# A change to a kernel

A Trainium2 kernel in Tile for eight cores. Each change is traced through the code before it is run; then its result is given, and at the end why.

## The inputs

From the reference program:

~~~python
D_MODEL = 1024
BATCH = 1
SEQ = 512
DEPTH = 1
HEAD_DIM = 64
DILATED_GROUPS = ((128, 1), (512, 4), (2048, 16))
N_DIL = len(DILATED_GROUPS)
HEADS_PER_GROUP = 8
N_ATTN_HEADS = N_DIL * HEADS_PER_GROUP
ATTN_WIDTH = N_ATTN_HEADS * HEAD_DIM
ATTN_OUT_WIDTH = HEADS_PER_GROUP * HEAD_DIM
ATTN_BLOCK = 128
N_REL_BUCKETS = 32
REL_MAX_DISTANCE = 2048
D_INNER = 2 * D_MODEL
SSM_HEAD_DIM = 64
N_SSM_HEADS = D_INNER // SSM_HEAD_DIM
N_SSM_GROUPS = 4
HEADS_PER_SSM_GROUP = N_SSM_HEADS // N_SSM_GROUPS
D_STATE = 128
CONV_WIDTH = 4
SSD_CHUNK = 128
XBC_WIDTH = D_INNER + 2 * N_SSM_GROUPS * D_STATE
N_BRANCHES = 2
D_FF = -(-8 * D_MODEL // (3 * 256)) * 256
IN_PROJ_WIDTH = 3 * ATTN_WIDTH + D_INNER + XBC_WIDTH + N_SSM_HEADS + N_BRANCHES * D_MODEL
EPS = 1e-6
kernel_name = "hybrid_dilated_attn_ssd_gated_block"
_drawn_inputs = setup_float32
def setup_float32(seed: int = 0) -> dict:
    key = jax.random.key(0)
    ks = jax.random.split(key, 20)
    f32 = jnp.float32
    nrm = lambda k, shape, scale: jax.random.normal(k, shape, f32) * scale
    dt0 = jnp.exp(jax.random.uniform(ks[5], (DEPTH, N_SSM_HEADS), f32, math.log(1e-3), math.log(1e-1)))
    return {
        "x": nrm(ks[0], (BATCH, SEQ, D_MODEL), 1.0),
        "norm1_w": 1.0 + nrm(ks[1], (DEPTH, D_MODEL), 0.02),
        "w_in": nrm(ks[2], (DEPTH, D_MODEL, IN_PROJ_WIDTH), D_MODEL ** -0.5),
        "conv_w": nrm(ks[3], (DEPTH, CONV_WIDTH, XBC_WIDTH), CONV_WIDTH ** -0.5),
        "conv_b": nrm(ks[4], (DEPTH, XBC_WIDTH), 0.02),
        "dt_bias": dt0 + jnp.log(-jnp.expm1(-dt0)),
        "a_log": jnp.log(jax.random.uniform(ks[6], (DEPTH, N_SSM_HEADS), f32, 1.0, 16.0)),
        "d_skip": 1.0 + nrm(ks[7], (DEPTH, N_SSM_HEADS), 0.1),
        "ssm_norm_w": 1.0 + nrm(ks[8], (DEPTH, D_INNER), 0.02),
        "w_attn_branch": nrm(ks[9], (DEPTH, ATTN_OUT_WIDTH, D_MODEL), ATTN_OUT_WIDTH ** -0.5),
        "w_ssm_branch": nrm(ks[10], (DEPTH, D_INNER, D_MODEL), D_INNER ** -0.5),
        "w_out": nrm(ks[11], (DEPTH, D_MODEL, D_MODEL), D_MODEL ** -0.5),
        "norm2_w": 1.0 + nrm(ks[12], (DEPTH, D_MODEL), 0.02),
        "w_ffn_in": nrm(ks[13], (DEPTH, D_MODEL, 2 * D_FF), D_MODEL ** -0.5),
        "w_ffn_out": nrm(ks[14], (DEPTH, D_FF, D_MODEL), D_FF ** -0.5),
        "rel_bias": nrm(ks[15], (N_REL_BUCKETS, N_ATTN_HEADS), 0.5),
        "final_norm_w": 1.0 + nrm(ks[16], (D_MODEL,), 0.02),
    }
def setup_float32(seed=0):
    import zlib
    import numpy as np
    out = dict(_drawn_inputs(seed))
    spreads = {}
    factors = {'norm1_w': 3.174,
     'conv_b': 3.836,
     'ssm_norm_w': 5.367,
     'norm2_w': 4.333,
     'final_norm_w': 23.35,
     'd_skip': 41.698}
    for name, (base, spread) in spreads.items():
        noise = np.random.default_rng([zlib.crc32(name.encode()), seed]).standard_normal(out[name].shape)
        drawn = base * np.exp(spread * noise) if base else spread * noise
        out[name] = __import__('jax').numpy.asarray(drawn.astype(out[name].dtype))
    for name, factor in factors.items():
        out[name] = (out[name] * factor).astype(out[name].dtype)
    return out
def setup_inputs():
    return {k: jnp.asarray(v).astype(jnp.bfloat16) for k, v in setup_float32(0).items()}
~~~

## The kernel

This version passes the check below. Lines that stand in the diff are not repeated here, as marked.

~~~python
import numpy as np
import ml_dtypes
import concourse.bass as bass
from concourse import mybir
BF = mybir.dt.bfloat16
F32 = mybir.dt.float32
ACT = mybir.ActivationFunctionType
ALU = mybir.AluOpType
AX = mybir.AxisListType
EPS = 1e-6
ALL = ("core_a", "core_b", "hbm")
NEG = -1e30
def input_shard_spec():
    return {
        "w_attn_branch": (None, None, ALL),
        "w_ssm_branch": (None, None, ALL),
        "w_out": (None, None, ALL),
        "w_ffn_out": (None, None, ALL),
    }
def _bucket(d):
    d = np.asarray(d)
    df = np.maximum(d, 1).astype(np.float32)
    large = 16 + (np.log(df / np.float32(16)) / np.float32(np.log(2048 / 16)) * np.float32(16)).astype(np.int32)
    large = np.minimum(large, 31)
    return np.where(d < 16, d, large)
EW = 640
def _consts():
    i = np.arange(128)
    ident = (i[:, None] == i[None, :])
    flip = (i[:, None] + i[None, :] == 127)
    tri = (i[:, None] <= i[None, :])
    strict = (i[:, None] > i[None, :])
    ones = np.ones((128, 128))
    c = np.concatenate([ident, flip, tri, strict, ones], axis=1).astype(np.float32)
    oh = np.zeros((33, 3, EW), np.float32)
    s = 511 - np.arange(EW)
    for g, (window, dil) in enumerate(((128, 1), (512, 4), (2048, 16))):
        ok = (s >= 0) & (s % dil == 0) & (s <= window)
        b = _bucket(np.clip(s, 0, None))
        oh[b[ok], g, np.nonzero(ok)[0]] = 1.0
        oh[32, g, ~ok] = 1.0
    return c.astype(ml_dtypes.bfloat16), oh.reshape(33, 3 * EW).astype(ml_dtypes.bfloat16)
def kernel(tc, ins, outs):
    nc = tc.nc
    G8 = [list(range(8))]
    cst_np, oh_np = _consts()
    cst_d = nc.inline_tensor(cst_np, name="kc_cst")
    oh_d = nc.inline_tensor(oh_np, name="kc_oh")
    escr = nc.dram_tensor("kc_escr", [3, EW], BF)
    pid = nc.sync.partition_id()
    grp = pid // 2
    x = ins["x"]
    w_in = ins["w_in"]
    out = outs[0]
    wk = w_in[0, :, :].rearrange("(k p) c -> p k c", p=128)
    OQ, OK_, OV, OZ, OX, ODT, OG = 0, 1536, 3072, 4608, 6656, 9728, 9760
    from contextlib import ExitStack
    es = ExitStack()
    with es:
        es.enter_context(nc.allow_non_contiguous_dma(reason="parameter columns"))
        es.enter_context(nc.allow_low_precision(reason="bf16 operands"))
        P1 = es.enter_context(tc.sbuf_pool(name="p1", bufs=1))
        PS = es.enter_context(tc.psum_pool(name="ps", bufs=1))
# ... lines 64 to 69 stand in the diff
            return P1.tile(shape, dt, name=name)
        def big(name, shape=(128, 512), dt=F32):
            return PS.tile(list(shape), dt, name=name, tag="big", bufs=5)
# ... lines 73 to 85 stand in the diff
            ks = slice(4 * h, 4 * h + 4)
            nc.sync.dma_start(out=wxs[:, ks, :], in_=wk[:, ks, bass.ds(pid * 256 + OX, 256)])
        nc.sync.dma_start(out=wbc[:, :, 0:128], in_=wk[:, :, bass.ds(grp * 128 + (OX + 2048), 128)])
        cw = sb([128, 4, 4], BF, "cw")
        cb = sb([128, 4], BF, "cb")
        cwd = ins["conv_w"]
        cbd = ins["conv_b"]
        for m in range(4):
            if m < 2:
                off = pid * 256 + 128 * m
            else:
                off = grp * 128 + (2048 + 512 * (m - 2))
            nc.sync.dma_start(out=cw[:, m, :], in_=cwd[0, :, bass.ds(off, 128)].rearrange("t p -> p t"))
            nc.sync.dma_start(out=cb[:, m:m + 1], in_=cbd[0:1, bass.ds(off, 128)].rearrange("o p -> p o"))
        nc.sync.dma_start(out=wbc[:, :, 128:256], in_=wk[:, :, bass.ds(grp * 128 + (OX + 2560), 128)])
        oh = sa([33, 3, EW], BF, "oh")
        nc.scalar.dma_start(out=oh[:], in_=oh_d[:, :].rearrange("b (g m) -> b g m", g=3))
        relc = sb([33, 3], BF, "relc")
        nc.vector.memset(relc[:], NEG)
        nc.sync.dma_start(out=relc[0:32, :], in_=ins["rel_bias"][:, :].rearrange("b (g h) -> b g h", g=3)[:, :, bass.ds(pid, 1)])
        wt = sa([128, 8, 456], BF, "wt")
        for g in range(3):
            nc.sync.dma_start(out=wt[:, :, 64 * g:64 * g + 64], in_=wk[:, :, bass.ds(pid * 64 + (OV + 512 * g), 64)])
        nc.sync.dma_start(out=wt[:, :, 192:196], in_=wk[:, :, bass.ds(pid * 4 + ODT, 4)])
        nc.sync.dma_start(out=wt[:, :, 196:452], in_=wk[:, :, bass.ds(pid * 256 + OZ, 256)])
        hp = sb([128, 3, 4], BF, "hp")
        for i, nm in enumerate(("dt_bias", "a_log", "d_skip")):
            nc.sync.dma_start(out=hp[:, i, :], in_=ins[nm][0:1, bass.ds(pid * 4, 4)].to_broadcast([128, 4]))
        wqk = sa([128, 8, 384], BF, "wqk")
        for b, base in enumerate((OQ, OQ + 512, OK_, OK_ + 512, OQ + 1024, OK_ + 1024)):
            nc.sync.dma_start(out=wqk[:, :, 64 * b:64 * b + 64], in_=wk[:, :, bass.ds(pid * 64 + base, 64)])
        nhalf = sb([128, 4], F32, "nhalf")
        nc.gpsimd.memset(nhalf[:], -0.5)
        def rsqrt(dst, src_ap, n):
            nc.gpsimd.tensor_tensor(out=dst, in0=src_ap, in1=nhalf[:, 0:n], op=ALU.pow)
        ysnd = [sb([128, 258], BF, f"ysnd{t}") for t in range(4)]
        ybuf = [sb([128, 8, 258], BF, f"ybuf{t}") for t in range(4)]
        asnd = [sb([64, 128], BF, f"asnd{t}") for t in range(4)]
        abuf = [sb([64, 8, 128], BF, f"abuf{t}") for t in range(4)]
        msnd = [sb([128, 128], BF, f"msnd{t}") for t in range(4)]
        mbuf = [sb([128, 8, 128], BF, f"mbuf{t}") for t in range(4)]
        hsnd = [sb([128, 130], BF, f"hsnd{t}") for t in range(4)]
        hbuf = [sb([128, 8, 130], BF, f"hbuf{t}") for t in range(4)]
        usnd = [sb([128, 384], BF, f"usnd{t}") for t in range(4)]
        ubuf = [sb([128, 8, 384], BF, f"ubuf{t}") for t in range(4)]
        osnd = [sb([128, 130], BF, f"osnd{t}") for t in range(4)]
        obuf = [sb([128, 8, 130], BF, f"obuf{t}") for t in range(4)]
        for t in range(4):
            nc.gpsimd.memset(usnd[t][96:128, :], 0.0)
        cc = es.enter_context(tc.collective(
            replica_groups=G8, sems=24,
            shared_outs=[b[:] for b in (*ybuf, *abuf, *mbuf, *hbuf, *ubuf, *obuf)]))
        sems = list(cc.sems)
        def allgather(dst, src):
            s = sems.pop(0)
            n = cc.remote_dma_broadcast_einops(dst[:], src[:], remote_sem=s, repeat="R p f -> S p R f")
            cc.wait_inc(s, n, acquire=[dst[:]])
# ... lines 143 to 207 stand in the diff
        zs = [sa([128, 256], BF, f"zs{c}") for c in range(4)]
        dtr = sb([128, 4, 4], F32, "dtr")
        for c in range(4):
            ps = big("pst")
            for k in range(8):
                nc.tensor.matmul(ps[:, 0:452], xT[:, k, c * 128:(c + 1) * 128], wt[:, k, 0:452], start=(k == 0), stop=(k == 7))
            nc.vector.scalar_tensor_tensor(out=dtr[:, c, :], in0=ps[:, 192:196], scalar=rs[:, c:c + 1], in1=hpf[:, 0, :], op0=ALU.mult, op1=ALU.add)
            zt = WA.tile([128, 256], F32, name="zt")
            nc.scalar.activation(out=zt[:], in_=ps[:, 196:452], func=ACT.Tanh, scale=hr[:, c:c + 1])
            nc.vector.scalar_tensor_tensor(out=zs[c][:], in0=zt[:], scalar=1.0, in1=ps[:, 196:452], op0=ALU.add, op1=ALU.mult)
            nc.scalar.activation(out=vt[c][:], in_=ps[:, 0:192], func=ACT.Copy, scale=rs[:, c:c + 1])
# ... lines 219 to 241 stand in the diff
            (nc.vector if c == 0 else nc.gpsimd).tensor_tensor(
                out=mv[c], in0=tri.unsqueeze(1).to_broadcast([128, 4, 128]),
                in1=dta[:, 4 * c:4 * c + 4].unsqueeze(2).to_broadcast([128, 4, 128]), op=ALU.mult)
# ... lines 245 to 263 stand in the diff
        nwo = sb([128, 2], BF, "nwo")
        nc.sync.dma_start(out=nwo[:], in_=ins["ssm_norm_w"][0, bass.ds(pid * 256, 256)].rearrange("(p k) -> p k", k=2))
        w2o = sb([128, 1], BF, "w2o")
        nc.sync.dma_start(out=w2o[:], in_=ins["norm2_w"][0, bass.ds(pid * 128, 128)].rearrange("(p k) -> p k", k=1))
        ws = sb([128, 16, 128], BF, "ws")
        nc.sync.dma_start(out=ws[:].rearrange("p (s k) c -> p s k c", k=2), in_=ins["w_ssm_branch"][0, :, :].rearrange("(s p k) c -> p s k c", p=128, k=2))
        wa = sb([64, 8, 128], BF, "wa")
        nc.sync.dma_start(out=wa[:], in_=ins["w_attn_branch"][0, :, :].rearrange("(s p) c -> p s c", p=64))
        wo = sb([128, 8, 128], BF, "wo")
        nc.sync.dma_start(out=wo[:], in_=ins["w_out"][0, :, :].rearrange("(s p) c -> p s c", p=128))
        xo = sb([128, 4, 128], BF, "xo")
        nc.sync.dma_start(out=xo[:], in_=x[0, :, :].rearrange("(t p) c -> p t c", p=128)[:, :, bass.ds(pid * 128, 128)])
        wf = sb([128, 8, 704], BF, "wf")
        fk = ins["w_ffn_in"][0, :, :].rearrange("(k p) c -> p k c", p=128)
        for j in range(2):
            nc.sync.dma_start(out=wf[:, :, 352 * j:352 * j + 352], in_=fk[:, :, bass.ds(pid * 352 + 2816 * j, 352)])
        wd = sb([128, 8, 3, 128], BF, "wd")
        fo = ins["w_ffn_out"][0, :, :].rearrange("(s r) c -> s r c", s=8)
        nc.sync.dma_start(out=wd[0:117, :, :, :], in_=fo[:, 0:351, :].rearrange("s (r k) c -> r s k c", k=3))
        nc.sync.dma_start(out=wd[117:118, :, 0, :], in_=fo[:, 351:352, :].rearrange("s r c -> r s c"))
        fwo = sb([128, 128], BF, "fwo")
        nc.sync.dma_start(out=fwo[:], in_=ins["final_norm_w"][bass.ds(pid * 128, 128)].unsqueeze(0).to_broadcast([128, 128]))
        nwf = sb([128, 2], F32, "nwf")
        nc.gpsimd.tensor_copy(out=nwf[:], in_=nwo[:])
        w2f = sb([128, 1], F32, "w2f")
        nc.gpsimd.tensor_copy(out=w2f[:], in_=w2o[:])
        qT = [sa([128, 512], BF, f"qT{i}") for i in range(2)]
        kT = [sa([128, 512], BF, f"kT{i}") for i in range(2)]
        for i in range(3):
            ps = big("psq")
            for k in range(8):
                nc.tensor.matmul(ps[:], wqk[:, k, 128 * i:128 * i + 128], xT[:, k, :], start=(k == 0), stop=(k == 7))
            if i == 0:
                nc.vector.scalar_tensor_tensor(out=qT[0][:], in0=ps[:], scalar=0.125, in1=rb[:], op0=ALU.mult, op1=ALU.mult)
            elif i == 1:
# ... lines 299 to 313 stand in the diff
            nc.scalar.activation(out=L[:].rearrange("p h i -> p (h i)"), in_=pss[:], func=ACT.Exp)
            pst = sm("ptr", (128, 384), BF)
            nc.tensor.transpose(pst[:, 0:128], xc[0][:, cs], ident)
            nc.tensor.transpose(pst[:, 128:256], xc[1][:, cs], ident)
            nc.tensor.transpose(pst[:, 256:384], BT[:, cs], ident)
            bt = WA.tile([128, 128], BF, name="btok")
            nc.scalar.copy(out=bt[:], in_=pst[:, 256:384])
            xdt = WA.tile([128, 4, 64], BF, name="xdt")
            nc.vector.tensor_tensor(out=xdt[:], in0=pst[:, 0:256].rearrange("p (h d) -> p h d", h=4),
                                    in1=dt[:, c, :].unsqueeze(2).to_broadcast([128, 4, 64]), op=ALU.mult)
            psc = sm("pcb")
# ... lines 325 to 335 stand in the diff
                if c == 0:
                    nc.vector.tensor_copy(out=st[:], in_=psn[:, 0:256])
                else:
                    std = WA.tile([128, 4, 64], F32, name="std")
                    nc.gpsimd.tensor_tensor(out=std[:], in0=st_prev[:].rearrange("p (h d) -> p h d", h=4),
                                            in1=dec[:, 2, c, :].unsqueeze(2).to_broadcast([128, 4, 64]), op=ALU.mult)
                    nc.vector.tensor_tensor(out=st[:], in0=psn[:, 0:256], in1=std[:].rearrange("p h d -> p (h d)"), op=ALU.add)
                states.append(st)
            psy = big("py")
            nc.tensor.matmul(psy[:, 0:128], xc[0][:, cs], dD[:, 0, :], start=True, stop=False)
            nc.tensor.matmul(psy[:, 128:256], xc[1][:, cs], dD[:, 1, :], start=False, stop=False)
            for h in range(4):
                nc.tensor.matmul(psy[:, 64 * h:64 * h + 64], M[:, h, :], xdt[:, h, :], start=False, stop=(h == 3 and c == 0))
            if c > 0:
                nc.tensor.matmul(psy[:, 256:512], CT[:, cs], st_prev[:], start=False, stop=True)
            yg = WA.tile([128, 256], BF, name="yg")
            if c > 0:
                tmp = WA.tile([128, 4, 64], F32, name="ytmp")
                nc.vector.tensor_tensor(out=tmp[:], in0=psy[:, 256:512].rearrange("p (h d) -> p h d", h=4),
                                        in1=dec[:, 0, c, :].unsqueeze(2).to_broadcast([128, 4, 64]), op=ALU.mult)
                nc.vector.tensor_tensor(out=tmp[:].rearrange("p h d -> p (h d)"), in0=psy[:, 0:256], in1=tmp[:].rearrange("p h d -> p (h d)"), op=ALU.add)
                nc.vector.scalar_tensor_tensor(out=yg[:], in0=tmp[:].rearrange("p h d -> p (h d)"), scalar=hr[:, c:c + 1], in1=zs[c][:], op0=ALU.mult, op1=ALU.mult)
            else:
                nc.vector.scalar_tensor_tensor(out=yg[:], in0=psy[:, 0:256], scalar=hr[:, c:c + 1], in1=zs[c][:], op0=ALU.mult, op1=ALU.mult)
            yss = WA.tile([128, 1], F32, name="yss")
# ... lines 361 to 366 stand in the diff
                nc.tensor.transpose(psT[:, k * 128:(k + 1) * 128], yv[:, k, :], ident)
# ... lines 368 to 408 stand in the diff
                b1 = min(nb, b0 + 4)
# ... lines 410 to 440 stand in the diff
            nc.vector.tensor_reduce(out=gm[:], in_=ssq_, axis=AX.XY, op=ALU.add)
            gm2 = W2.tile([128, 4], F32, name="gm2")
            nc.vector.tensor_scalar(out=gm2[:], in0=gm[:], scalar1=1.0 / 512, scalar2=EPS, op0=ALU.mult, op1=ALU.add)
            gr = W2.tile([128, 4], F32, name="gr")
            rsqrt(gr[:], gm2[:], 4)
            psS = big("pSS")
            for g in range(4):
# ... lines 448 to 486 stand in the diff
            sq2 = W2.tile([128, 1], F32, name="sq2")
            nc.vector.tensor_scalar(out=sq2[:], in0=sq[:], scalar1=4.0 / 1024, scalar2=4 * EPS, op0=ALU.mult, op1=ALU.add)
            r2 = W2.tile([128, 1], F32, name="r2")
            rsqrt(r2[:], sq2[:], 1)
            r22 = W2.tile([128, 1], F32, name="r22")
            nc.vector.scalar_tensor_tensor(out=r22[:], in0=r2[:], scalar=2.0, in1=r2[:], op0=ALU.mult, op1=ALU.mult)
            pgt = big("pfg")
            pup = big("pfu")
            for s in range(8):
# ... lines 496 to 533 stand in the diff
~~~

## The check

Each version is built for the chip and then run in the instruction-level simulator with its race detector on. The run must end, and the outputs must be finite and agree with the reference within bounds. A version can fail by a data race, a semaphore race, a deadlock, NaN or inf, wrong values, a read of memory that it has not written, or a refusal by the build. The simulator fills memory that was never written with NaN and refuses most reads of bytes that still belong to an earlier tile. Tile gives a tile its slot at its first write; tiles of one tag take their slots in the order in which the code first writes them, while other ready work may be reordered; a deadlock over slots is found when the kernel is built.

## Change 1, to the kernel above

~~~diff
--- before.py
+++ after.py
@@ -64,6 +64,7 @@
         esA = ExitStack()
         PA = esA.enter_context(tc.sbuf_pool(name="pa", bufs=1))
         WA = esA.enter_context(tc.sbuf_pool(name="wa2", bufs=2))
+        W2 = esA.enter_context(tc.sbuf_pool(name="w2", bufs=2))
         def sa(shape, dt, name, tag=None):
             return PA.tile(shape, dt, name=name, tag=tag or name)
         def sb(shape, dt, name):
@@ -73,13 +74,19 @@
         def sm(name, shape=(128, 512), dt=F32):
             return PS.tile(list(shape), dt, name=name, tag="sm", bufs=3)
         x_sb = [sa([128, 1024], BF, f"x{t}") for t in range(4)]
+        idt = sb([128, 128], BF, "idt")
+        ident = idt[:]
+        w1 = sb([128, 8], BF, "w1")
+        cst = sb([128, 512], BF, "cst")
+        flip, tri, strict, ones = [cst[:, i * 128:(i + 1) * 128] for i in range(4)]
+        wrm = sb([128, 512], BF, "wrm")
+        nc.vector.memset(wrm[:], 0.0)
         for t in range(4):
-            (nc.sync if t % 2 == 0 else nc.scalar).dma_start(out=x_sb[t][:], in_=x[0, t * 128:(t + 1) * 128, :])
-        cst = sb([128, 640], BF, "cst")
-        nc.scalar.dma_start(out=cst[:], in_=cst_d[:, :])
-        ident, flip, tri, strict, ones = [cst[:, i * 128:(i + 1) * 128] for i in range(5)]
-        w1 = sb([128, 8], BF, "w1")
-        nc.scalar.dma_start(out=w1[:], in_=ins["norm1_w"][0, :].rearrange("(k p) -> p k", p=128))
+            nc.sync.dma_start(out=x_sb[t][:], in_=x[0, t * 128:(t + 1) * 128, :])
+            if t == 0:
+                nc.scalar.dma_start(out=idt[:], in_=cst_d[:, 0:128])
+                nc.scalar.dma_start(out=w1[:], in_=ins["norm1_w"][0, :].rearrange("(k p) -> p k", p=128))
+        nc.scalar.dma_start(out=cst[:], in_=cst_d[:, 128:640])
         wxs = sa([128, 8, 256], BF, "wxs")
         wbc = sa([128, 8, 256], BF, "wbc")
         for h in range(2):
@@ -143,65 +150,95 @@
         def put_sum(dst, s_):
             nc.vector.tensor_copy(out=dst[:, 0:1], in_=s_[:])
             nc.vector.tensor_tensor(out=dst[:, 1:2], in0=s_[:], in1=dst[:, 0:1], op=ALU.subtract)
+        ENG = mybir.EngineType
+        man = ExitStack()
+        man.enter_context(tc.manual_schedule(engines={ENG.PE}))
+        pw = big("pw")
+        for i in range(9):
+            nc.tensor.matmul(pw[:], wrm[:, 0:128], wrm[:], start=True, stop=True)
         w1f = sb([128, 8], F32, "w1f")
         nc.vector.tensor_copy(out=w1f[:], in_=w1[:])
         xT = sa([128, 8, 512], BF, "xT")
         ssq = sb([128, 4], F32, "ssq")
+        def square(t):
+            junk = W2.tile([128, 1024], BF, name="junk", tag="ot")
+            if t < 3:
+                nc.scalar.activation(out=junk[:], in_=x_sb[t][:], func=ACT.Square, accum_out=ssq[:, t:t + 1])
+            else:
+                nc.vector.tensor_tensor_reduce(out=junk[:], in0=x_sb[t][:], in1=x_sb[t][:], scale=1.0, scalar=0.0,
+                                               op0=ALU.mult, op1=ALU.add, accum_out=ssq[:, t:t + 1])
         for t in range(4):
             ts_ = slice(t * 128, (t + 1) * 128)
             pt_ = big("pxT", (128, 1024), BF)
             for k in range(8):
                 nc.tensor.transpose(pt_[:, k * 128:(k + 1) * 128], x_sb[t][:, k * 128:(k + 1) * 128], ident)
-            nc.vector.tensor_tensor(out=xT[:, 0:5, ts_], in0=pt_[:, 0:640].rearrange("p (k c) -> p k c", k=5),
-                                    in1=w1f[:, 0:5].unsqueeze(2).to_broadcast([128, 5, 128]), op=ALU.mult)
-            for k in range(5, 8):
+            nc.vector.tensor_tensor(out=xT[:, 0:6, ts_], in0=pt_[:, 0:768].rearrange("p (k c) -> p k c", k=6),
+                                    in1=w1f[:, 0:6].unsqueeze(2).to_broadcast([128, 6, 128]), op=ALU.mult)
+            for k in range(6, 8):
                 nc.scalar.activation(out=xT[:, k, ts_], in_=pt_[:, k * 128:(k + 1) * 128], func=ACT.Copy, scale=w1f[:, k:k + 1])
+        for t in range(4):
+            square(t)
         hr = sb([128, 4], F32, "hr")
         rs = sb([128, 4], F32, "rs")
-        prb = big("prb")
-        for t in range(4):
-            junk = WA.tile([128, 1024], BF, name="junk", tag="cth", bufs=2)
-            if t < 2:
-                nc.scalar.activation(out=junk[:], in_=x_sb[t][:], func=ACT.Square, accum_out=ssq[:, t:t + 1])
-            else:
-                nc.vector.tensor_tensor_reduce(out=junk[:], in0=x_sb[t][:], in1=x_sb[t][:], scale=1.0, scalar=0.0,
-                                               op0=ALU.mult, op1=ALU.add, accum_out=ssq[:, t:t + 1])
         ms = sb([128, 4], F32, "ms")
         nc.vector.tensor_scalar(out=ms[:], in0=ssq[:], scalar1=4.0 / 1024, scalar2=4 * EPS, op0=ALU.mult, op1=ALU.add)
         rsqrt(hr[:], ms[:], 4)
         nc.vector.tensor_scalar(out=rs[:], in0=hr[:], scalar1=2.0, scalar2=None, op0=ALU.mult)
-        for t in range(4):
-            ts_ = slice(t * 128, (t + 1) * 128)
-            dgh = WA.tile([128, 128], BF, name="dgh")
-            nc.vector.tensor_scalar(out=dgh[:], in0=ident, scalar1=rs[:, t:t + 1], scalar2=None, op0=ALU.mult)
-            dgl = WA.tile([128, 128], BF, name="dgl")
-            nc.vector.scalar_tensor_tensor(out=dgl[:], in0=ident, scalar=rs[:, t:t + 1], in1=dgh[:], op0=ALU.mult, op1=ALU.subtract)
-            nc.tensor.matmul(prb[:, ts_], ones, dgh[:], start=True, stop=False)
-            nc.tensor.matmul(prb[:, ts_], ones, dgl[:], start=False, stop=True)
         rb = sa([128, 512], F32, "rb")
-        nc.scalar.copy(out=rb[:], in_=prb[:])
         cwf = sb([128, 4, 4], F32, "cwf")
         nc.vector.tensor_scalar(out=cwf[:], in0=cw[:], scalar1=0.5, scalar2=None, op0=ALU.mult)
         cbf = sb([128, 4], F32, "cbf")
         nc.vector.tensor_scalar(out=cbf[:], in0=cb[:], scalar1=0.5, scalar2=None, op0=ALU.mult)
         xc = [sa([128, 512], BF, f"xc{m}") for m in range(4)]
-        for m in range(4):
+        BT, CT = xc[2], xc[3]
+        def proj_conv(m):
             wm = wxs if m < 2 else wbc
             ps = big("psp")
             for k in range(8):
                 nc.tensor.matmul(ps[:], wm[:, k, (m % 2) * 128:(m % 2) * 128 + 128], xT[:, k, :], start=(k == 0), stop=(k == 7))
-            xr = sa([128, 516], BF, f"xr{m}", tag=f"x{m}")
+            return ps
+        def conv(m, ps):
+            xr = WA.tile([128, 516], BF, name="xr")
             nc.vector.memset(xr[:, 0:3], 0.0)
             nc.vector.tensor_tensor(out=xr[:, 3:515], in0=ps[:], in1=rb[:], op=ALU.mult)
-            acc = WA.tile([128, 512], F32, name="cacc", bufs=2)
+            acc = sa([128, 512], F32, f"cacc{m}", tag=f"x{m % 2}")
             nc.scalar.activation(out=acc[:], in_=xr[:, 0:512], func=ACT.Identity, scale=cwf[:, m, 0:1], bias=cbf[:, m:m + 1])
             for j in range(1, 4):
                 nc.vector.scalar_tensor_tensor(out=acc[:], in0=xr[:, j:j + 512], scalar=cwf[:, m, j:j + 1], in1=acc[:],
                                                op0=ALU.mult, op1=ALU.add)
-            th = WA.tile([128, 512], F32, name="cth", tag="cth", bufs=2)
+            th = sa([128, 512], F32, f"cth{m}", tag=f"x{2 + m % 2}")
             nc.scalar.activation(out=th[:], in_=acc[:], func=ACT.Tanh)
             nc.vector.scalar_tensor_tensor(out=xc[m][:], in0=th[:], scalar=1.0, in1=acc[:], op0=ALU.add, op1=ALU.mult)
-        BT, CT = xc[2], xc[3]
+        ps0 = proj_conv(0)
+        prb = sm("prb")
+        dgh4 = W2.tile([128, 4, 128], BF, name="dgh4", tag="sg")
+        dgl4 = W2.tile([128, 4, 128], BF, name="dgl4", tag="sg")
+        for t in range(4):
+            ts_ = slice(t * 128, (t + 1) * 128)
+            dgh = dgh4[:, t, :]
+            nc.scalar.activation(out=dgh, in_=ident, func=ACT.Copy, scale=rs[:, t:t + 1])
+            dgl = dgl4[:, t, :]
+            nc.vector.scalar_tensor_tensor(out=dgl, in0=ident, scalar=rs[:, t:t + 1], in1=dgh, op0=ALU.mult, op1=ALU.subtract)
+        ps1 = proj_conv(1)
+        for t in range(4):
+            ts_ = slice(t * 128, (t + 1) * 128)
+            nc.tensor.matmul(prb[:, ts_], ones, dgh4[:, t, :], start=True, stop=False)
+            nc.tensor.matmul(prb[:, ts_], ones, dgl4[:, t, :], start=False, stop=True)
+        nc.scalar.copy(out=rb[:], in_=prb[:])
+        conv(0, ps0)
+        conv(1, ps1)
+        conv(2, proj_conv(2))
+        conv(3, proj_conv(3))
+        esb = sa([1, 3, EW], BF, "esb")
+        for g in range(3):
+            for h0, hn in ((0, 512), (512, EW - 512)):
+                pe_ = sm("pe")
+                nc.tensor.matmul(pe_[0:1, 0:hn], relc[:, g:g + 1], oh[:, g, h0:h0 + hn], start=True, stop=True)
+                nc.scalar.copy(out=esb[:, g, h0:h0 + hn], in_=pe_[0:1, 0:hn])
+        nc.scalar.dma_start(out=escr[:, :].unsqueeze(0), in_=esb[:])
+        hka = sa([128, 3, 512], BF, "hka", tag="wbc")
+        HK = [hka[:, g, :] for g in range(3)]
+        nc.scalar.dma_start(out=hka[:], in_=bass.AP(escr, 0, [[1, 128], [EW, 3], [1, 512]]))
         hpf = sb([128, 3, 4], F32, "hpf")
         nc.vector.tensor_copy(out=hpf[:], in_=hp[:])
         vt = [sa([128, 192], BF, f"v{c}") for c in range(4)]
@@ -219,23 +256,18 @@
         dtf = dtr[:].rearrange("p c h -> p (c h)")
         nabs = sb([128, 16], F32, "nabs")
         nc.vector.scalar_tensor_tensor(out=nabs[:], in0=dtf, scalar=-1.0, in1=dtf, op0=ALU.mult, op1=ALU.min)
-        ex = sb([128, 16], F32, "ex")
-        nc.scalar.activation(out=ex[:], in_=nabs[:], func=ACT.Exp)
-        nega = sb([128, 4], F32, "nega")
-        nc.scalar.activation(out=nega[:], in_=hpf[:, 1, :], func=ACT.Exp)
+        ex = sb([128, 20], F32, "ex")
+        nc.scalar.activation(out=ex[:, 16:20], in_=hpf[:, 1, :], func=ACT.Exp)
+        nc.scalar.activation(out=ex[:, 0:16], in_=nabs[:], func=ACT.Exp)
+        nega = ex[:, 16:20]
         lnv = sb([128, 16], F32, "lnv")
-        nc.scalar.activation(out=lnv[:], in_=ex[:], func=ACT.Ln, bias=1.0)
+        nc.scalar.activation(out=lnv[:], in_=ex[:, 0:16], func=ACT.Ln, bias=1.0)
         dt = sb([128, 4, 4], F32, "dt")
         nc.vector.scalar_tensor_tensor(out=dt[:].rearrange("p c h -> p (c h)"), in0=dtf, scalar=0.0, in1=lnv[:], op0=ALU.max, op1=ALU.add)
         dta = sb([128, 16], BF, "dta")
         nc.vector.scalar_tensor_tensor(out=dta[:].rearrange("p (c h) -> p c h", h=4), in0=dt[:], scalar=-1.0,
-                                       in1=nega[:].unsqueeze(1).to_broadcast([128, 4, 4]), op0=ALU.mult, op1=ALU.mult)
-        psd = sm("psd")
-        nc.tensor.matmul(psd[:, 0:16], tri, dta[:], start=True, stop=True)
-        nc.tensor.matmul(psd[:, 16:32], strict, dta[:], start=True, stop=True)
-        nc.tensor.matmul(psd[:, 32:48], ones, dta[:], start=True, stop=True)
+                                       in1=nega.unsqueeze(1).to_broadcast([128, 4, 4]), op0=ALU.mult, op1=ALU.mult)
         dec = sb([128, 3, 4, 4], F32, "dec")
-        nc.scalar.activation(out=dec[:].rearrange("p a c h -> p (a c h)"), in_=psd[:, 0:48], func=ACT.Exp)
         mva = sa([128, 4, 4, 128], BF, "mva", tag="wxs")
         mv = [mva[:, c, :, :] for c in range(4)]
         for c in range(4):
@@ -245,19 +277,7 @@
         dD = sa([128, 2, 128], BF, "dD")
         for h in range(4):
             t_, o_ = h // 2, 64 * (h % 2)
-            nc.vector.tensor_scalar(out=dD[:, t_, o_:o_ + 64], in0=ident[:, o_:o_ + 64], scalar1=hpf[:, 2, h:h + 1], scalar2=None, op0=ALU.mult)
-        esb = sa([1, 3, EW], BF, "esb")
-        for g in range(3):
-            for h0, hn in ((0, 512), (512, EW - 512)):
-                pe_ = sm("pe")
-                nc.tensor.matmul(pe_[0:1, 0:hn], relc[:, g:g + 1], oh[:, g, h0:h0 + hn], start=True, stop=True)
-                nc.scalar.copy(out=esb[:, g, h0:h0 + hn], in_=pe_[0:1, 0:hn])
-        nc.scalar.dma_start(out=escr[:, :].unsqueeze(0), in_=esb[:])
-        hka = sa([128, 3, 512], BF, "hka", tag="wbc")
-        HK = [hka[:, g, :] for g in range(3)]
-        for g in range(3):
-            src = bass.AP(escr, g * EW, [[1, 128], [1, 512]])
-            nc.scalar.dma_start(out=HK[g], in_=src)
+            nc.gpsimd.tensor_scalar(out=dD[:, t_, o_:o_ + 64], in0=ident[:, o_:o_ + 64], scalar1=hpf[:, 2, h:h + 1], scalar2=None, op0=ALU.mult)
         wg = sa([128, 8, 256], BF, "wg")
         for j in range(2):
             nc.sync.dma_start(out=wg[:, :, 128 * j:128 * j + 128], in_=wk[:, :, bass.ds(pid * 128 + (OG + 1024 * j), 128)])
@@ -299,15 +319,22 @@
                 nc.vector.tensor_tensor(out=kT[0][:], in0=ps[:], in1=rb[:], op=ALU.mult)
             else:
                 nc.vector.scalar_tensor_tensor(out=qT[1][0:64, :], in0=ps[0:64, :], scalar=0.125, in1=rb[0:64, :], op0=ALU.mult, op1=ALU.mult)
-                k2 = WA.tile([128, 512], BF, name="k2", bufs=1)
+                k2 = W2.tile([128, 512], BF, name="k2", tag="u")
                 nc.vector.tensor_tensor(out=k2[64:128, :], in0=ps[64:128, :], in1=rb[64:128, :], op=ALU.mult)
                 nc.scalar.copy(out=kT[1][0:64, :], in_=k2[64:128, :])
+        psd = sm("psd")
+        nc.tensor.matmul(psd[:, 0:16], tri, dta[:], start=True, stop=True)
+        nc.tensor.matmul(psd[:, 16:32], strict, dta[:], start=True, stop=True)
+        nc.tensor.matmul(psd[:, 32:48], ones, dta[:], start=True, stop=True)
+        nc.scalar.activation(out=dec[:].rearrange("p a c h -> p (a c h)"), in_=psd[:, 0:48], func=ACT.Exp)
         P2 = sa([128, 2, 1280], BF, "P2", tag="wt")
         PT2 = sa([128, 2, 1280], BF, "PT2", tag="wqk")
+        gta = sa([128, 4, 256], F32, "gta", tag="esb")
+        gt = [gta[:, c, :] for c in range(4)]
+        S1, AT = {}, {}
         states = [None]
-        def ssd(c):
+        def s1(c):
             cs = slice(c * 128, (c + 1) * 128)
-            st_prev = states[-1]
             pss = big("pseg")
             nc.tensor.matmul(pss[:], strict, mv[c].rearrange("p h i -> p (h i)"), start=True, stop=True)
             L = WA.tile([128, 4, 128], BF, name="L")
@@ -325,11 +352,18 @@
             nc.tensor.matmul(psc[:, 0:128], BT[:, cs], CT[:, cs], start=True, stop=True)
             cbm = WA.tile([128, 128], BF, name="cbm")
             nc.vector.tensor_tensor(out=cbm[:], in0=psc[:, 0:128], in1=tri, op=ALU.mult)
-            M = WA.tile([128, 4, 128], BF, name="M")
-            nc.vector.tensor_tensor(out=M[:], in0=L[:], in1=cbm[:].unsqueeze(1).to_broadcast([128, 4, 128]), op=ALU.mult)
+            xw = None
             if c < 3:
                 xw = WA.tile([128, 4, 64], BF, name="xw")
                 nc.gpsimd.tensor_tensor(out=xw[:], in0=xdt[:], in1=dec[:, 1, c, :].unsqueeze(2).to_broadcast([128, 4, 64]), op=ALU.mult)
+            M = WA.tile([128, 4, 128], BF, name="M")
+            nc.vector.tensor_tensor(out=M[:], in0=L[:], in1=cbm[:].unsqueeze(1).to_broadcast([128, 4, 128]), op=ALU.mult)
+            S1[c] = (bt, xdt, xw, M)
+        def s2(c):
+            cs = slice(c * 128, (c + 1) * 128)
+            bt, xdt, xw, M = S1[c]
+            st_prev = states[-1]
+            if c < 3:
                 psn = sm("pstate")
                 nc.tensor.matmul(psn[:, 0:256], bt[:], xw[:].rearrange("p h d -> p (h d)"), start=True, stop=True)
                 st = WA.tile([128, 256], BF, name="st")
@@ -361,6 +395,9 @@
             junk2 = WA.tile([128, 256], BF, name="junk2")
             nc.scalar.activation(out=junk2[:], in_=yg[:], func=ACT.Square, accum_out=yss[:])
             put_sum(ysnd[c][:, 256:258], yss)
+            S1[c] = yg
+        def s3(c):
+            yg = S1[c]
             psT = sm("pyt", (128, 256), BF)
             yv = yg[:].rearrange("p (q k) -> p k q", k=2)
             for k in range(2):
@@ -368,41 +405,65 @@
             nc.scalar.activation(out=ysnd[c][:, 0:128], in_=psT[:, 0:128], func=ACT.Copy, scale=nwf[:, 0:1])
             nc.vector.tensor_scalar(out=ysnd[c][:, 128:256], in0=psT[:, 128:256], scalar1=nwf[:, 1:2], scalar2=None, op0=ALU.mult)
             allgather(ybuf[c], ysnd[c])
-        def attn(c):
+        def a1(c):
             cs = slice(c * 128, (c + 1) * 128)
             lo0 = max(0, 128 * (c - 1))
             widths = [128 * (c + 1) - lo0, 128 * (c + 1), 128 * (c + 1)]
             P = P2[:, c % 2, :]
+            groups, cur = [], []
+            for g in range(3):
+                if cur and sum(widths[i] for i in cur) + widths[g] > 512:
+                    groups.append(cur)
+                    cur = []
+                cur.append(g)
+            groups.append(cur)
+            ng = len(groups)
             mx = WA.tile([128, 3], F32, name="mx")
-            pg = []
-            for g in range(3):
-                if g < 2:
-                    q_, k_, pr = qT[0], kT[0], slice(64 * g, 64 * g + 64)
-                else:
-                    q_, k_, pr = qT[1], kT[1], slice(0, 64)
-                lo = lo0 if g == 0 else 0
-                w = widths[g]
+            banks = []
+            for b, gs in enumerate(groups):
                 ps = big("pS")
-                hx = lo + 128 * (3 - c)
-                nc.tensor.matmul(ps[:, 0:w], flip, HK[g][:, hx:hx + w], start=True, stop=False)
-                nc.tensor.matmul(ps[:, 0:w], q_[pr, cs], k_[pr, lo:lo + w], start=False, stop=True)
-                nc.vector.reduce_max(out=mx[:, g:g + 1], in_=ps[:, 0:w], axis=AX.X)
-                pg.append(ps)
-            nm = WA.tile([128, 1], F32, name="nm")
-            nc.vector.tensor_reduce(out=nm[:], in_=mx[:], axis=AX.X, op=ALU.max, negate=True)
+                o = 0
+                for g in gs:
+                    if g < 2:
+                        q_, k_, pr = qT[0], kT[0], slice(64 * g, 64 * g + 64)
+                    else:
+                        q_, k_, pr = qT[1], kT[1], slice(0, 64)
+                    lo = lo0 if g == 0 else 0
+                    w = widths[g]
+                    hx = lo + 128 * (3 - c)
+                    nc.tensor.matmul(ps[:, o:o + w], flip, HK[g][:, hx:hx + w], start=True, stop=False)
+                    nc.tensor.matmul(ps[:, o:o + w], q_[pr, cs], k_[pr, lo:lo + w], start=False, stop=True)
+                    o += w
+                nc.vector.tensor_reduce(out=mx[:, b:b + 1], in_=ps[:, 0:o], axis=AX.X, op=ALU.max, negate=(ng == 1))
+                banks.append((ps, o))
+            if ng == 1:
+                nm = mx
+            else:
+                nm = WA.tile([128, 1], F32, name="nm")
+                nc.vector.tensor_reduce(out=nm[:], in_=mx[:, 0:ng], axis=AX.X, op=ALU.max, negate=True)
             den = WA.tile([128, 3], F32, name="den")
             off = 0
+            for b, (ps, o) in enumerate(banks):
+                nc.scalar.activation(out=P[:, off:off + o], in_=ps[:, 0:o], func=ACT.Exp, bias=nm[:, 0:1], accum_out=den[:, b:b + 1])
+                off += o
             blocks = []
+            off = 0
             for g in range(3):
-                nc.scalar.activation(out=P[:, off:off + widths[g]], in_=pg[g][:, 0:widths[g]], func=ACT.Exp, bias=nm[:], accum_out=den[:, g:g + 1])
                 lo = lo0 if g == 0 else 0
                 for b in range(widths[g] // 128):
                     blocks.append((g, lo // 128 + b, off + 128 * b))
                 off += widths[g]
-            dsum = WA.tile([128, 1], F32, name="dsum")
-            nc.vector.tensor_reduce(out=dsum[:], in_=den[:], axis=AX.X, op=ALU.add)
             rden = WA.tile([128, 1], F32, name="rden")
-            nc.vector.reciprocal(out=rden[:], in_=dsum[:])
+            if ng == 1:
+                nc.vector.reciprocal(out=rden[:], in_=den[:, 0:1])
+            else:
+                dsum = WA.tile([128, 1], F32, name="dsum")
+                nc.vector.tensor_reduce(out=dsum[:], in_=den[:, 0:ng], axis=AX.X, op=ALU.add)
+                nc.vector.reciprocal(out=rden[:], in_=dsum[:])
+            AT[c] = (blocks, rden)
+        def a2(c):
+            blocks, rden = AT[c]
+            P = P2[:, c % 2, :]
             PT = PT2[:, c % 2, :]
             nb = len(blocks)
             for b0 in range(0, nb, 4):
@@ -410,31 +471,34 @@
                 pp = sm("pPT", (128, 512), BF)
                 for i in range(b0, b1):
                     nc.tensor.transpose(pp[:, (i - b0) * 128:(i - b0 + 1) * 128], P[:, blocks[i][2]:blocks[i][2] + 128], ident)
-                if b0 % 8 == 0:
+                if b0 % 8 == 4:
                     nc.vector.tensor_copy(out=PT[:, b0 * 128:b1 * 128], in_=pp[:, 0:(b1 - b0) * 128])
                 else:
                     nc.scalar.copy(out=PT[:, b0 * 128:b1 * 128], in_=pp[:, 0:(b1 - b0) * 128])
+        def a3(c):
+            blocks, rden = AT[c]
+            PT = PT2[:, c % 2, :]
+            nb = len(blocks)
             pso = sm("pO")
             for i, (g, kb, _) in enumerate(blocks):
                 nc.tensor.matmul(pso[:, 0:64], PT[:, i * 128:(i + 1) * 128], vt[kb][:, 64 * g:64 * g + 64], start=(i == 0), stop=(i == nb - 1))
             o_ = WA.tile([128, 64], BF, name="o_")
             nc.scalar.activation(out=o_[:], in_=pso[:, 0:64], func=ACT.Copy, scale=rden[:])
+            AT[c] = o_
+        def a4(c):
             pat = sm("paT", (64, 128), BF)
-            nc.tensor.transpose(pat[:], o_[:], ident)
+            nc.tensor.transpose(pat[:], AT[c][:], ident)
             nc.vector.tensor_copy(out=asnd[c][:], in_=pat[:])
             allgather(abuf[c], asnd[c])
-        for c in range(4):
-            ssd(c)
-            attn(c)
-        gt = [sb([128, 256], F32, f"g{c}") for c in range(4)]
-        for c in range(4):
+        def gates(c):
             ps = big("psg")
             for k in range(8):
                 nc.tensor.matmul(ps[:, 0:256], xT[:, k, c * 128:(c + 1) * 128], wg[:, k, :], start=(k == 0), stop=(k == 7))
-            nc.scalar.activation(out=gt[c][:], in_=ps[:, 0:256], func=ACT.Tanh, scale=hr[:, c:c + 1])
-        esA.close()
-        W2 = es.enter_context(tc.sbuf_pool(name="w2", bufs=2, reuse_waits="tile"))
-        for t in range(4):
+            nc.scalar.activation(out=gt[c], in_=ps[:, 0:256], func=ACT.Tanh, scale=hr[:, c:c + 1])
+        MS, MT_, HT_, UT_ = {}, {}, {}, {}
+        h1a = sa([128, 4, 128], F32, "h1a", tag="oh")
+        h1 = [h1a[:, t, :] for t in range(4)]
+        def mS(t):
             yb = ybuf[t]
             ssq_ = yb[:, :, 256:258].rearrange("p (g two) o -> p g two o", two=2)
             gm = W2.tile([128, 4], F32, name="gm")
@@ -448,39 +512,45 @@
                 for i in range(4):
                     s, kk = 2 * g + i // 2, i % 2
                     nc.tensor.matmul(psS[:, g * 128:(g + 1) * 128], yb[:, s, kk * 128:(kk + 1) * 128], ws[:, 2 * s + kk, :], start=(i == 0), stop=(i == 3))
-            psA = sm("pA")
-            for s in range(8):
-                nc.tensor.matmul(psA[:, 0:128], abuf[t][:, s, :], wa[:, s, :], start=(s == 0), stop=(s == 7))
             S = W2.tile([128, 128], F32, name="S")
             nc.vector.tensor_scalar(out=S[:], in0=psS[:, 0:128], scalar1=gr[:, 0:1], scalar2=None, op0=ALU.mult)
             for g in range(1, 4):
                 nc.vector.scalar_tensor_tensor(out=S[:], in0=psS[:, g * 128:(g + 1) * 128], scalar=gr[:, g:g + 1], in1=S[:], op0=ALU.mult, op1=ALU.add)
             nc.vector.scalar_tensor_tensor(out=S[:], in0=gt[t][:, 128:256], scalar=1.0, in1=S[:], op0=ALU.add, op1=ALU.mult)
+            MS[t] = S
+        def mA(t):
+            S = MS[t]
+            psA = sm("pA")
+            for s in range(8):
+                nc.tensor.matmul(psA[:, 0:128], abuf[t][:, s, :], wa[:, s, :], start=(s == 0), stop=(s == 7))
             A = W2.tile([128, 128], F32, name="A")
             nc.vector.scalar_tensor_tensor(out=A[:], in0=gt[t][:, 0:128], scalar=1.0, in1=psA[:, 0:128], op0=ALU.add, op1=ALU.mult)
             mg = W2.tile([128, 128], BF, name="mg")
             nc.vector.tensor_tensor(out=mg[:], in0=A[:], in1=S[:], op=ALU.add)
+            MT_[t] = mg
+        def mT(t):
             pm = sm("pmT", (128, 128), BF)
-            nc.tensor.transpose(pm[:], mg[:], ident)
+            nc.tensor.transpose(pm[:], MT_[t][:], ident)
             nc.scalar.mul(out=msnd[t][:], in_=pm[:], mul=0.5)
             allgather(mbuf[t], msnd[t])
-        h1 = [sb([128, 128], F32, f"h1_{t}") for t in range(4)]
-        for t in range(4):
+        def hH(t):
             ph = sm("pH")
             for s in range(8):
                 nc.tensor.matmul(ph[:, 0:128], mbuf[t][:, s, :], wo[:, s, :], start=(s == 0), stop=(s == 7))
-            nc.vector.tensor_tensor(out=h1[t][:], in0=ph[:, 0:128], in1=xo[:, t, :], op=ALU.add)
             hb = W2.tile([128, 128], BF, name="hb")
-            nc.vector.tensor_copy(out=hb[:], in_=h1[t][:])
+            nc.vector.tensor_tensor(out=hb[:], in0=ph[:, 0:128], in1=xo[:, t, :], op=ALU.add)
+            nc.vector.tensor_tensor(out=h1[t], in0=ph[:, 0:128], in1=xo[:, t, :], op=ALU.add)
             hss = W2.tile([128, 1], F32, name="hss")
             junk3 = W2.tile([128, 128], BF, name="junk3")
-            nc.scalar.activation(out=junk3[:], in_=h1[t][:], func=ACT.Square, accum_out=hss[:])
+            nc.scalar.activation(out=junk3[:], in_=h1[t], func=ACT.Square, accum_out=hss[:])
             put_sum(hsnd[t][:, 128:130], hss)
+            HT_[t] = hb
+        def hT(t):
             pm = sm("phT", (128, 128), BF)
-            nc.tensor.transpose(pm[:], hb[:], ident)
+            nc.tensor.transpose(pm[:], HT_[t][:], ident)
             nc.scalar.activation(out=hsnd[t][:, 0:128], in_=pm[:], func=ACT.Copy, scale=w2f[:])
             allgather(hbuf[t], hsnd[t])
-        for t in range(4):
+        def fF(t):
             hbt = hbuf[t]
             sq = W2.tile([128, 1], F32, name="sq")
             nc.vector.tensor_reduce(out=sq[:], in_=hbt[:, :, 128:130], axis=AX.XY, op=ALU.add)
@@ -496,38 +566,52 @@
                 nc.tensor.matmul(pgt[:, 0:352], hbt[:, s, 0:128], wf[:, s, 0:352], start=(s == 0), stop=(s == 7))
             for s in range(8):
                 nc.tensor.matmul(pup[:, 0:352], hbt[:, s, 0:128], wf[:, s, 352:704], start=(s == 0), stop=(s == 7))
-            sg = W2.tile([128, 352], F32, name="sg")
+            sg = W2.tile([128, 352], F32, name="sg", tag="sg")
             nc.scalar.activation(out=sg[:], in_=pgt[:, 0:352], func=ACT.Tanh, scale=r2[:])
             nc.vector.scalar_tensor_tensor(out=sg[:], in0=sg[:], scalar=1.0, in1=pgt[:, 0:352], op0=ALU.add, op1=ALU.mult)
-            u = W2.tile([128, 352], BF, name="u")
+            u = W2.tile([128, 352], BF, name="u", tag="u")
             nc.vector.scalar_tensor_tensor(out=u[:], in0=pup[:, 0:352], scalar=r22[:], in1=sg[:], op0=ALU.mult, op1=ALU.mult)
+            UT_[t] = u
+        def uT(t):
+            u = UT_[t]
             pu = sm("puT", (128, 384), BF)
             for kk, n in ((0, 118), (1, 117), (2, 117)):
                 nc.tensor.transpose(pu[0:n, kk * 128:(kk + 1) * 128], u[:, kk:kk + 3 * (n - 1) + 1:3], ident)
             nc.scalar.copy(out=usnd[t][0:118, 0:128], in_=pu[0:118, 0:128])
             nc.vector.tensor_copy(out=usnd[t][0:117, 128:384], in_=pu[0:117, 128:384])
             allgather(ubuf[t], usnd[t])
-        for t in range(4):
+        def oO(t):
             po = sm("pOut")
             for s in range(8):
                 for kk, n in ((0, 118), (1, 117), (2, 117)):
                     nc.tensor.matmul(po[:, 0:128], ubuf[t][0:n, s, kk * 128:(kk + 1) * 128], wd[0:n, s, kk, :],
                                      start=(s == 0 and kk == 0), stop=(s == 7 and kk == 2))
             o2 = W2.tile([128, 128], F32, name="o2")
-            nc.vector.tensor_tensor(out=o2[:], in0=po[:, 0:128], in1=h1[t][:], op=ALU.add)
-            nc.vector.tensor_tensor(out=osnd[t][:, 0:128], in0=o2[:], in1=fwo[:], op=ALU.mult)
+            nc.vector.tensor_tensor(out=o2[:], in0=po[:, 0:128], in1=h1[t], op=ALU.add)
             oss = W2.tile([128, 1], F32, name="oss")
             junk4 = W2.tile([128, 128], BF, name="junk4")
             nc.scalar.activation(out=junk4[:], in_=o2[:], func=ACT.Square, accum_out=oss[:])
+            nc.vector.tensor_tensor(out=osnd[t][:, 0:128], in0=o2[:], in1=fwo[:], op=ALU.mult)
             put_sum(osnd[t][:, 128:130], oss)
             allgather(obuf[t], osnd[t])
-        for t in range(4):
+        def fin(t):
             sq = W2.tile([128, 1], F32, name="sq3")
             nc.vector.tensor_reduce(out=sq[:], in_=obuf[t][:, :, 128:130], axis=AX.XY, op=ALU.add)
             sq2 = W2.tile([128, 1], F32, name="sq4")
             nc.vector.tensor_scalar(out=sq2[:], in0=sq[:], scalar1=1.0 / 1024, scalar2=EPS, op0=ALU.mult, op1=ALU.add)
             r3 = W2.tile([128, 1], F32, name="r3")
             rsqrt(r3[:], sq2[:], 1)
-            ot = W2.tile([128, 8, 128], BF, name="ot")
+            ot = W2.tile([128, 8, 128], BF, name="ot", tag="ot")
             nc.vector.tensor_scalar(out=ot[:], in0=obuf[t][:, :, 0:128], scalar1=r3[:], scalar2=None, op0=ALU.mult)
             nc.sync.dma_start(out=out[0, t * 128:(t + 1) * 128, :], in_=ot[:].rearrange("p s c -> p (s c)"))
+        def run(plan):
+            for item in plan.split():
+                f, i = item.split(":")
+                fns[f](int(i))
+        fns = dict(s1=s1, s2=s2, s3=s3, a1=a1, a2=a2, a3=a3, a4=a4, g=gates, mS=mS, mA=mA, mT=mT, hH=hH, hT=hT, fF=fF,
+                   uT=uT, oO=oO, fin=fin)
+        run("a1:0 s1:0 g:0 s2:0 a2:0 s1:1 a1:1 s3:0 a3:0 s2:1 g:1 a2:1 a4:0 s1:2 s3:1 a1:2 a3:1 s2:2 g:2 a2:2 a4:1 s1:3 s3:2 a1:3 a3:2 s2:3 "
+            "mS:0 a4:2 a2:3 mA:0 s3:3 g:3 a3:3 mS:1 mT:0 mA:1 a4:3 mS:2")
+        run("hH:0 mA:2 mT:1 mS:3 hT:0 mT:2 hH:1 mA:3 hT:1 fF:0 mT:3 hH:2 uT:0 hT:2 fF:1 hH:3 oO:0 uT:1 hT:3 fF:2 fin:0 oO:1 uT:2 fF:3 fin:1 oO:2 uT:3 fin:2 oO:3 fin:3")
+        man.close()
+        esA.close()
~~~

### Trace

1. The hunks in order:
   - Pool `w2` opens beside `pa` and `wa2`.
   - `cst` splits into `idt` plus a 512-column `cst`; `wrm` is new; the x loads all go on sync.
   - PE runs under `manual_schedule`, with nine warm-up matmuls into `pw`.
   - The square, conv and `rb` code is reordered, with tags `ot`, `sg`, `x0`..`x3`. `esb`/`hka` move up and become one DMA.
   - `ex` gains four columns, `psd` moves later, and `dD` goes to gpsimd.
   - `k2` takes tag `u`, and `gta` takes tag `esb`.
   - `ssd`/`attn` split into stages, with scores packed into shared banks.
   - The tail splits into stages driven by `run`, `h1a` takes tag `oh`, and `reuse_waits` goes.

2. Constants. `_consts` concatenates ident, flip, tri, strict, ones. `cst_d[:, 0:128]` is ident. Columns 128..639 are the other four, and `for i in range(4)` names them in that order. `wrm` is memset before `pw` reads it. Nothing reads `pw`.

3. Space: `w2` no longer follows `esA.close()`. Bytes per partition, each tile rounded to 32:
   - p1: send and receive buffers with constants and parameter columns 86208; small tiles before `nwo` 896, making 87104; `nwo`..`w2f` 128; `ws` 4096, `wa` 2048, `wo` 2048, `xo` 1024, `wf` 11264, `wd` 6144, `fwo` 256. Total 114112.
   - pa: x 8192, wxs 4096, wbc 4096, oh 3840, wt 7296, wqk 6144, xT 8192, rb 2048, xc 4096, vt 1536, zs 2048, esb 4096 (set by `gta`), dD 512, wg 4096, qT and kT 4096. Total 64384.
   - wa2: 9568 twice, 19136, now without the old `cacc`, `cth`, `k2`, `dgh`, `dgl`.
   - w2: 7424 twice, 14848.

   The sum is 212480. The Trainium skill gives about 208 KiB usable after the descriptor scratch, about 212,800 bytes. That leaves about 350 bytes. The same count for the old peak gives 210624, which built. It fits, narrowly, and this remains the main residual risk.

4. Are the retagged slots large enough, and free in time? `cacc` and `cth` are 2048 bytes, equal to an x tile. `cacc2` follows `cacc0` in `x0`, and `cacc0`'s last reader writes `xc[0]`. `gta` first writes in `gates(0)`, after the `esb` store. `h1a` first writes in `hH(0)`, long after the six `oh` matmuls. `dgh4` and `dgl4` take the two `sg` slots, and both are read by the `prb` matmuls long before `sg`. `k2` is written and read only on partitions 64..127. None needs a later tile.

5. `hka` DMA: `[[1, 128], [EW, 3], [1, 512]]` reaches 127 + 1280 + 511 = 1918, inside 1920. For each g it equals the old `g * EW` read. Could it run ahead of the `escr` store? Both touch the same DRAM tensor and Tile's access history orders the read after the write, so being on the same queue is not what the order rests on. `wbc`'s last reader is `proj_conv(3)`, printed before it.

6. Does packing scores into one bank lose a partial sum?
   - c=0: widths 128, 128, 128 make one group of 384.
   - c=1: 256, 256, 256 make [0, 1] of 512 and [2].
   - c=2: 256, 384, 384 make three groups.
   - c=3: 256, 512, 512 make three groups.

   In a shared bank the second `start=True` clears the bits of the whole bank, per the Trainium skill's PSUM page, but not the data. PE is held in program order, so the earlier range already has its flip and q·k matmuls. Nothing accumulates there later. Both `prb` matmuls of one t also finish before the next t. `psd` holds single matmuls. The sums survive.

7. Softmax indices. For ng=1, `mx[:, 0:1]` is already negated and serves as the bias. For ng=2 or 3, `mx[:, 0:ng]` and `den[:, 0:ng]` read only written columns. `P` is filled contiguously: c=3 gives 256 + 512 + 512 = 1280, its width. `blocks` advances by the same widths.

8. Could the fixed PE order lock over PSUM slots? `big` has five slots and `sm` three. At the start `pw` and four `pxT` fill `big`; `ps0` needs one released, and `pw` has only its PE writes. `a1:3` holds three `pS` until Exp, and its maxima need only those three. `fF` holds two. `ptr` is freed by `bt` and `xdt`, `pcb` by `cbm`, and `pO` by `o_`, all without later PE work. No bank waits on a PE instruction behind the one asking for it.

9. Tiles held between stages, two slots each:
   - `rden` of `a1:2` needs `rden` 0 released by `a3:0`, which is earlier in the plan. `a1:3` needs `a3:1`, also earlier.
   - `yg`: `s3:0` precedes `s2:1`, and so on to `s3:2` before `s2:3`.
   - `o_`: `a4:0` precedes `a3:1`; `a4:2` precedes `a3:3`.
   - `mg`: at `mA:2` only `mg` 1 is live, since `mT:0` is done. `mT:1` precedes `mA:3`.
   - `S`: `mA:0` precedes `mS:2`, and `mA:1` precedes `mS:3`.
   - `hb` and `u` alternate with `hT` and `uT`.

   `P2[:, 0]` is rewritten by `a1:2` after `a2:0` reads it. `PT2[:, 0]` is rewritten by `a2:2` after `a3:0`. No demand precedes its release.

10. Collectives. Six gathers times four tiles give 24 pops for `sems=24`, each semaphore used once, each destination buffer distinct. The plan calls every stage 0..3 once. `mS:0` follows `s3:0`, `mA:0` follows `a4:0`, `hH:0` follows `mT:0`, `fF:0` follows `hT:0`, `oO:0` follows `uT:0`, and `fin:0` follows `oO:0`. The later indices keep that order. All cores run the same plan, so a PE stalled on a gather has already passed its own part of that send.

11. New operands. gpsimd `tensor_scalar` for `dD` reads `ident` and `hpf`, both in SBUF. The two `hH` adds each have one PSUM input, so `hb` rounds the same sum as before. `nega` reads `ex[:, 16:20]`, written by its own Exp. `dec` is written after `psd` and before `s1:0`. `xr` is read to column 514, and columns 0..514 are written.

12. Forecast: no certain fault was found. The riskiest new access is the shared score bank, closed by the pinned PE order that completes each range before the next `start=True`. The remaining doubt is the SBUF margin of about 350 bytes, which points to a refusal by the build if anything unprinted takes space. The version should pass.

Verdict before the run: it passes the check (chance of passing: 77 in 100).

### Result

The version failed with a data race.

~~~text
concourse.bass_interp.WorkerRaceCondition: Worker process crashed during simulation: 1 (exit code 1), 2 (exit code 1), 3 (exit code 1), 4 (exit code 1), 5 (exit code 1), 6 (exit code 1), 7 (exit code 1), 8 (exit code 1)
Worker 1 raised bass_rust.PsumBankConflict: PSUM bank conflict (core 0): PE WRITE(pS_594) and the earlier PE WRITE(pS_594) both use PSUM bank 1, partitions 0-31, and nothing orders them: the earlier instruction is PE instruction #296 and engine PE is only synchronized with PE instructions through #270. PSUM collision: two Tensor Engine matmuls from different row tiles (stationary operands at SBUF partitions 0 and 64, tiling mode 64x128) write the same PSUM bank quadrant (partitions 0-127 and 0-127) without ordering. The PE array runs different row tiles of one tiling mode concurrently; on trn2 [cut]
Prior Instruction I-596 :  PE Matmult out=[dt.float32@pS_594_set:[[512, 128], [1, 128]]] in=[dt.bfloat16@kT0_549_set:[[512, 64], [1, 128]], dt.bfloat16@qT0_547_set:[[512, 64], [1, 128]]] start_tensor_calc=False stop_tensor_calc=True tile_size=(64, 128) tile_position=(0, 0) ldweights=False  layer=timed_kernel
Current Instruction I-598 :  PE Matmult out=[dt.float32@pS_594_set+128:[[512, 128], [1, 128]]] in=[dt.bfloat16@kT0_549_set+32768:[[512, 64], [1, 128]], dt.bfloat16@qT0_547_set+32768:[[512, 64], [1, 128]]] start_tensor_calc=False stop_tensor_calc=True tile_size=(64, 128) tile_position=(64, 0) ldweights=False  layer=timed_kernel
Prior Instruction Traceback:
File "kernel.py", line 613, in kernel
run("a1:0 s1:0 g:0 s2:0 a2:0 s1:1 a1:1 s3:0 a3:0 s2:1 g:1 a2:1 a4:0 s1:2 s3:1 a1:2 a3:1 s2:2 g:2 a2:2 a4:1 s1:3 s3:2 a1:3 a3:2 s2:3 "
File "kernel.py", line 610, in run
fns[f](int(i))
File "kernel.py", line 435, in a1
nc.tensor.matmul(ps[:, o:o + w], q_[pr, cs], k_[pr,
~~~

## Trying a fix

The message reports two TensorE writes to `pS_594`, bank 1: I-596 at column 0 with operands at partition 0, and I-598 at column 128 with operands at partition 64. Both have tile size 64x128; the explanation is cut after "on trn2". In `a1(0)` the widths 128, 128, 128 form one group, so g=0 reads `kT[0]` and `qT[0]` rows 0..63 and g=1 rows 64..127 into one `ps`. Program order does not keep different row tiles apart, and the full-height flip between them did not satisfy the detector. The new packing loop set this off; `a1(1)` repeats it with [0, 1]. A repair must give row tile 64 its own bank. Since g=2 reads `kT[1]` rows 0..63, it can share with g=0. Grouping is the place: `P` and `blocks` must follow the same order.

~~~diff
--- before.py
+++ after.py
@@ -412,6 +412,6 @@
             P = P2[:, c % 2, :]
             groups, cur = [], []
-            for g in range(3):
-                if cur and sum(widths[i] for i in cur) + widths[g] > 512:
+            for g in (0, 2, 1):
+                if cur and (g == 1 or sum(widths[i] for i in cur) + widths[g] > 512):
                     groups.append(cur)
                     cur = []
@@ -449,5 +449,5 @@
             blocks = []
             off = 0
-            for g in range(3):
+            for g in (0, 2, 1):
                 lo = lo0 if g == 0 else 0
                 for b in range(widths[g] // 128):
~~~

Groups become [0, 2] and [1] for c=0 and c=1, and three single groups for c=2 and c=3, so no score bank mixes row tiles 0 and 64. `P` and `blocks` share the order 0, 2, 1, and the total stays at most 1280. `a1(0)` now takes two of five `big` slots, fewer than `a1(2)` already takes. The `ng` above 1 path serves every c. A later hidden fault is the main doubt. Chance of passing: 82 in 100.

The patched version passed the check.

The run confirms that the row-tile conflict is gone and that no second fault shows; the patched version was not run on a chip. The patch cures the fault and gives up the single score bank of c=0, leaving the `ng == 1` branches unused. "A repair must give row tile 64 its own bank" is too strong: ordering the two writes, or q and k of group 1 at partitions 0 to 63, would also do.

## Why change 1 failed

The rule is in the message and in the Trainium skill's PSUM page: different row tiles may not access one bank at the same time, and software must order them. Tile gives two TensorE writes to one tile queue order only. Before the change each score group had its own `ps = big("pS")`, which kept the row tiles in separate banks.

The skill measured such row-tile pairs on trn2 raising error 1004 or giving wrong sums, so a chip may be exposed; whether this pair, with a full-row matmul between, overlaps there was not tested.

The trace in hindsight. Step 6 went wrong. It asked only whether a second `start=True` would lose a sum, and closed on "PE is held in program order", an argument that step 12 repeats. Issue order was taken as enough between matmuls in one bank, and the operands' partitions were never examined. `pr = slice(64 * g, 64 * g + 64)` beside the packed `ps[:, o:o + w]` was the line to compare.

Step 3's byte totals hold on recount. Its margin was called the main residual risk, but this version got past the build into simulation, so space did not refuse it. Steps 8 and 9 found no deadlock, and the patched version keeps that schedule.

To carry over. When a change packs matmuls into one PSUM bank, compare the start partitions of their stationary operands: 64-row operands at partitions 0 and 64 are different row tiles, and where both run in one tiling mode and write the same bank quadrant, queue order on TensorE does not order their writes.
